# A change to a kernel

A Trainium2 kernel in raw Bass. Each change is traced through the code before it is run; then its result is given, and at the end why.

## The inputs

From the reference program:

~~~python
D_MODEL = 1024
BATCH = 1
SEQ = 512
DEPTH = 2
N_MIXERS = 4
D_FF = 2816
NORM_EPS = 1e-6
N_SUBLAYERS = 3
N_ADA = 3 * N_SUBLAYERS
POOL_WINDOWS = (2, 4, 8, 16)
POOL_GROUP = D_MODEL // len(POOL_WINDOWS)
POOL_MAX_W = max(POOL_WINDOWS)
FOX_HEADS = 16
FOX_HEAD_DIM = D_MODEL // FOX_HEADS
FOX_BLOCK = 128
S5_GROUP = 16
S5_GROUPS = D_MODEL // S5_GROUP
S5_STATE = 64
S5_DT_MIN = 1e-3
S5_DT_MAX = 1e-1
CONV_WIDTH = 3
LAYERS_PER_MIXER = tuple(len(range(m, DEPTH, N_MIXERS)) for m in range(N_MIXERS))
HEAD_DIM = 64
A_HEADS = 8
B_HEADS = 4
DILATED_CONFIGS = ((128, 1), (512, 4), (2048, 16))
MAX_WINDOW = 2048
Q_BLOCK = 128
A_WIDTH = A_HEADS * HEAD_DIM
B_QK_WIDTH = B_HEADS * 2 * HEAD_DIM
B_V_WIDTH = B_HEADS * 2 * HEAD_DIM
ATTN_IN = 3 * A_WIDTH + 2 * B_QK_WIDTH + B_V_WIDTH
ATTN_OUT = A_WIDTH + B_V_WIDTH
ATTN_SPLITS = (A_WIDTH, 2 * A_WIDTH, 3 * A_WIDTH, 3 * A_WIDTH + B_QK_WIDTH, 3 * A_WIDTH + 2 * B_QK_WIDTH)
LRU_WIDTH = D_MODEL
LRU_BLOCKS = 8
def setup_inputs(seed=0):
    out = dict(first_inputs(seed))
    for name, value in second_inputs(seed + 1).items():
        if name != "x":
            out[name + "_2"] = value
    return out
def setup_inputs(seed=0):
    import zlib
    import numpy as np
    out = dict(_drawn_inputs(seed))
    spreads = {}
    factors = {'norm_g': 3.893,
     'pool_scale': 3.228,
     'fox_q_gain': 8.0,
     'fox_k_gain': 8.0,
     'attn_norm_2': 3.626,
     'a_q_norm_2': 32.708,
     'a_k_norm_2': 40.372,
     'b_q_norm_2': 7.292,
     'b_k_norm_2': 7.352,
     'b_sub_norm_2': 157.857,
     'b_lam_q1_2': 32.448,
     'b_lam_k1_2': 200.0,
     'rec_norm_2': 20.439,
     'rec_conv_b_2': 13.783,
     'rec_gate_a_b_2': 58.646,
     'rec_gate_x_b_2': 57.278,
     'ffn_norm_2': 18.45,
     'ffn_conv_b_2': 31.924}
    for name, (base, spread) in spreads.items():
        noise = np.random.default_rng([zlib.crc32(name.encode()), seed]).standard_normal(out[name].shape)
        drawn = base * np.exp(spread * noise) if base else spread * noise
        out[name] = __import__('jax').numpy.asarray(drawn.astype(out[name].dtype))
    for name, factor in factors.items():
        out[name] = (out[name] * factor).astype(out[name].dtype)
    return out
~~~

## The kernel

This version passes the check below. Parts that the changes do not touch are left out, as marked.

~~~python
from contextlib import ExitStack
import numpy as np
import concourse.bass as bass
from concourse import mybir
F32, F32R, BF16, I32 = mybir.dt.float32, mybir.dt.float32r, mybir.dt.bfloat16, mybir.dt.int32
ALU = mybir.AluOpType
ACT = mybir.ActivationFunctionType
S, D, KT = 512, 1024, 8
DFF, FFN2 = 2816, 3072
NSUB = 6
ADA = 3 * D
EPS = 1e-6
RING = 4
# ... lines 14 to 16 left out
SEG = [0, 128, 384, 768, 1280]
# ... lines 18 to 26 left out
COL, NCOL = {}, 0
for _n, _w in _COLS:
    COL[_n] = NCOL
# ... lines 30 to 53 left out
        st = dict(f, kind=kind, **at)
        plan.append(st)
        add = dict(c=0, g=0, n=0, x=0, e=0, cv=0, q=0, a=0, o=0)
# ... lines 57 to 82 left out
    for st, after in zip(plan, plan[1:] + [None]):
# ... lines 84 to 87 left out
def build(nc, A, out, upto=None):
    plan, NCH = make_plan(upto)
    ctx = ExitStack()
    with ctx:
        def sb(name, shape, dt=F32, at=None):
            return (at or ctx).enter_context(nc.sbuf_tensor(name, shape, dt))
        def sem(name):
            return ctx.enter_context(nc.semaphore(name))
# ... lines 96 to 99 left out
        HH = sb("HH", [128, KT, S], F32R)
        HL = sb("HL", [128, KT, S], F32R)
        with ExitStack() as hidden:
            AH = sb("AH", [128, 12, S], F32R, hidden)
            AL = sb("AL", [128, 12, S], F32R, hidden)
# ... lines 105 to 107 left out
        with ExitStack() as temps:
            WK = sb("WK", [128, 4, S], F32, temps)
            SG = sb("SG", [128, 2, S], F32, temps)
            PR = sb("PR", [128, 2, S], F32, temps)
            HT = sb("HT", [128, 2, S], F32, temps)
# ... lines 113 to 116 left out
        TB = sb("TB", [128, 2, 1280])
        par = sb("par", [128, NCOL])
# ... lines 119 to 127 left out
        sp4 = sb("sp4", [128, 8, KT])
# ... lines 129 to 136 left out
        XIN = QB.rearrange("p k t -> p (k t)").rearrange("p (a c) -> p a c", a=4)
        ADA0 = arena[:, 4096:12288].rearrange("p (a c) -> p a c", a=4)
        OT = acc[:, 0, 0:1024].rearrange("p (s q w) -> p s q w", s=2, q=4)
        OTMP = acc[:, 0, 1024:1536].rearrange("p (q w) -> p q w", q=4)
        acc_tiles = acc[:, :, :].rearrange("p a c -> p (a c)").rearrange("p (k t) -> p k t", k=12)
        spare_tiles = piece[:, :, :].rearrange("p a c -> p (a c)").rearrange("p (k t) -> p k t", k=3)
        def lru_r(t):
            o = (4096 if t < 4 else 10240) + 512 * (t % 4)
            return arena[:, o:o + 512]
# ... lines 146 to 152 stand in the diff
        def gelu_at(i):
            return acc_tiles[:, 8:12, :] if i == 0 else WK[:, :, :]
        PS = [ctx.enter_context(nc.psum_tensor(f"PS{i}", [128, 4, 512], F32)) for i in range(2)]
        def attend_bank(b, g):
            return PS[(g + b // 4) % 2][:, b % 4, :]
        negcum = nc.dram_tensor("negcum", (HEADS, S), F32, kind="Internal").ap()
        raw_full = [sem(f"raw_full{r}") for r in range(RING)]
        hi_done, lo_done, chunk_used, bank_free = sem("hi_done"), sem("lo_done"), sem("chunk_used"), sem("bank_free")
        par_in, x_in, const_done = sem("par_in"), sem("x_in"), sem("const_done")
        ada0_in = [sem(f"ada0_in{i}") for i in range(4)]
        piece_in = [sem("piece_in0"), sem("piece_in1")]
        cond_done, ada0_step, ada_ready, ada_sum, gate_read, pool_step = (sem("cond_done"), sem("ada0_step"), sem("ada_ready"),
                                                               sem("ada_sum"), sem("gate_read"), sem("pool_step"))
        xt_done, x_ready, sq_ready, sq_added, sq_used, root_ready, rb_ready = (sem("xt_done"), sem("x_ready"), sem("sq_ready"), sem("sq_added"),
                                                                     sem("sq_used"), sem("root_ready"), sem("rb_ready"))
        ht_done, hh_done, h_ready, vec_step, act_step = (sem("ht_done"), sem("hh_done"), sem("h_ready"),
                                                         sem("vec_step"), sem("act_step"))
        gate_act, act_hi, a_ready, conv_base, tap_done, prod = (sem("gate_act"), sem("act_hi"), sem("a_ready"),
                                                                sem("conv_base"), sem("tap_done"), sem("prod"))
        qk_square, qk_stat, qk_var, qk_root, qk_done, v_half = (sem("qk_square"), sem("qk_stat"), sem("qk_var"),
                                                        sem("qk_root"), sem("qk_done"), sem("v_half"))
        f_neg, f_exp, cum_done, cum_out = sem("f_neg"), sem("f_exp"), sem("cum_done"), sem("cum_out")
        bias_in = [sem("bias_in0"), sem("bias_in1")]
        score_done, s_ready, p_ready, tr_done, pt_act, pt_vec = (sem("score_done"), sem("s_ready"), sem("p_ready"),
                                                                 sem("tr_done"), sem("pt_act"), sem("pt_vec"))
        pv_done, pv_read, sub_normed, o_turned, o_hi, o_ready = (sem("pv_done"), sem("pv_read"), sem("sub_normed"), sem("o_turned"), sem("o_hi"),
                                                    sem("o_ready"))
        lam_dot, lam_exp, sp_neg, sp_exp = sem("lam_dot"), sem("lam_exp"), sem("sp_neg"), sem("sp_exp")
# ... lines 181 to 189 stand in the diff
            c = COL[name] + i
            return par[:, c:c + n]
        def attn_scales(fox):
            return [0, 0, 1, 1] if fox else [2, 3, 4, 5]
        def qk_dst(fox, i):
            if fox:
                return (QB if i < 2 else KB)[:, 4 * (i % 2):4 * (i % 2) + 4, :]
            return (QB if i % 2 == 0 else KB)[:, 4 * (i // 2):4 * (i // 2) + 4, :]
        block = ctx.enter_context(nc.Block())
        @block.sync
        def _(sp):
            sp.dma_start(par[:, :], A["params"]).then_inc(par_in, 16)
# ... lines 202 to 227 left out
        def _(pl):
# ... lines 229 to 243 left out
            for m, (s, k, c, n) in enumerate(pieces):
# ... lines 245 to 254 left out
                if k == KT - 1 and c + n == ADA:
                    pl.wait_ge(pool_step, 2 * m + 2)
                    pl.sem_inc(ada_ready, 1)
                if m + 2 < len(pieces):
                    load_piece(m + 2)
            for st in plan:
                if st["kind"] == "attend":
                    if st["fox"]:
                        pl.wait_ge(cum_done, 1)
                        pl.dma_start(negcum, HT[0:HEADS, 0, :]).then_inc(cum_out, 16)
# ... lines 265 to 277 left out
                if st["kind"] == "rec":
                    for t in range(KT):
                        pl.wait_ge(rc_ready, t + 1)
                        if t >= 1:
                            pl.wait_ge(ix_done, 2 * t)
                        pl.tensor_tensor(lru_x, AH[:, t, :].bitcast(F32), AL[:, t, :].bitcast(F32), ALU.add)\
                            .then_inc(ix_done, 1)
                        pl.wait_ge(gates_done, 2 * t + 2)
                        pl.wait_ge(ix_done, 2 * t + 1)
                        pl.tensor_tensor(lru_i(t), lru_i(t), lru_x, ALU.mult).then_inc(ix_done, 1)
        @block.scalar
        def _(act):
            at = dict(split=0)
            F = nc.scalar.activation
            def split(c, dc=0):
                r = c % RING
                act.wait_ge(raw_full[r], dc * 4 + 16 * (c // RING + 1))
                if c >= RING:
                    act.wait_ge(chunk_used, dc + (c + 1 - RING))
                F(wh[:, r, :], raw[:, r, :], ACT.Copy).then_inc(hi_done, 1)
            def split_until(n):
                while at["split"] < min(n, NCH):
                    split(at["split"])
                    at["split"] += 1
# ... lines 302 to 339 left out
            def hidden_group(st, e, g, c_end, cv, j, dt, it):
# ... lines 341 to 343 left out
                else:
                    for t in range(4):
                        col = COL["ffnconv"] + ((st["conv"] * 12 + j) * 4 + t) * 4
# ... lines 347 to 354 left out
                if st["conv"] is None:
                    act.wait_ge(bank_free, g + 1 + it * 2)
# ... lines 357 to 359 left out
                F(dst, PR[:, :, :], ACT.Copy).then_inc(act_hi, 1)
            for st in plan:
                kind, c, g = st["kind"], st["c"], st["g"]
                if kind == "norm":
                    n = st["n"]
                    for k in range(KT):
                        if k < 7:
                            act.wait_ge(ht_done, 7 * n + k + 1)
                        else:
                            act.wait_ge(bank_free, g + 1)
                        if st["pool"]:
                            if k >= 2:
                                act.wait_ge(pool_out, k - 1)
                            F(PADS[:, k % 2, 16:16 + S], HT[:, k % 2, :], ACT.Identity,
                              bias=mod[:, st["s"], k:k + 1]).then_inc(pad_done, 1)
                            act.wait_ge(pool_out, k + 1)
                            F(HH[:, k, :], PR[:, k % 2, :], ACT.Copy).then_inc(hh_done, 1)
                        elif st["s"] is not None:
                            F(HH[:, k, :], HT[:, k % 2, :], ACT.Identity,
                              bias=mod[:, st["s"], k:k + 1]).then_inc(hh_done, 1)
                        else:
                            F(HH[:, k, :], HT[:, k % 2, :], ACT.Copy).then_inc(hh_done, 1)
# ... lines 382 to 412 left out
                elif kind == "attproj":
                    if st["fox"]:
                        split_until(c + 1 + RING)
                        act.wait_ge(f_neg, 1)
                        F(WK[0:HEADS, 1, :], WK[0:HEADS, 0, :], ACT.Exp).then_inc(f_exp, 1)
                        act.wait_ge(cum_done, 1)
                        c, g = c + 1, g + 1
                    for i in range(4):
                        c_end = c + 4
                        split_until(c_end + RING)
                        act.wait_ge(chunk_used, c_end)
                        dst = qk_dst(st["fox"], i)
                        q = st["q"] + i
                        for t in range(4):
                            F(dst[:, t, :], PS[g % 2][:, t, :], ACT.Copy).then_inc(act_step, 1)
                            if t == 0 and i > 0:
                                act.wait_ge(qk_done, 2 * q)
                            F(WK[:, t, :], PS[g % 2][:, t, :], ACT.Square).then_inc(qk_square, 1)
                        for p in range(2):
                            if p == 0:
                                act.wait_ge(qk_var, q + 1)
                            else:
                                act.wait_ge(bank_free, g + 1)
                            F(PR[:, :, :], SG[:, :, :], ACT.Abs_reciprocal_sqrt).then_inc(qk_root, 1)
# ... lines 437 to 443 left out
                    act.wait_ge(chunk_used, c + 8)
                    F(VB[:, 2:4, 512:1024], PS[(g + 1) % 2][:, 2:4, :], ACT.Copy).then_inc(v_half, 1)
                    split_until(c + 8 + RING)
                elif kind == "attend":
                    a0 = st["a"]
                    for i in range(HEADS + 4):
                        a = a0 + i
                        if i >= 5 and i % 2 == 1:
                            pair = (i - 5) // 2
                            act.wait_ge(o_turned, a0 // 2 + pair + 1)
                            scale = 1.0 if (st["fox"] or pair < 4) else gains[:, 6:7]
                            F(HH[:, pair, :], attend_bank(3, g), ACT.Copy, scale=scale).then_inc(o_hi, 1)
                        if 1 <= i < HEADS:
                            head_exp(a, i)
                        if 1 <= i <= HEADS:
                            act.wait_ge(tr_done, 3 * (a - 1) + 1)
                            if i >= 2 or a0 > 0:
                                act.wait_ge(pv_done, a - 1)
# ... lines 462 to 517 stand in the diff
                    split_until(RING)
        @block.vector
        def _(dve):
            at = dict(split=0, step=0)
            TT, TS, STT = nc.vector.tensor_tensor, nc.vector.tensor_scalar, nc.vector.scalar_tensor_tensor
            def link(ins):
                at["step"] += 1
                ins.then_inc(vec_step, 1)
                dve.wait_ge(vec_step, at["step"])
            def split(c, dc=0):
                r = c % RING
                dve.wait_ge(hi_done, dc + (c + 1))
                TT(wl[:, r, :], raw[:, r, :], wh[:, r, :].bitcast(F32), ALU.subtract).then_inc(lo_done, 1)
            def split_until(n):
                while at["split"] < min(n, NCH):
                    split(at["split"])
                    at["split"] += 1
            def rsqrt(y, v, t, last=None):
                link(TS(y.bitcast(I32), v.bitcast(I32), -0.5, RSQRT_SEED, ALU.mult, ALU.add))
                for i in range(3):
                    link(TT(t, v, y, ALU.mult))
                    link(STT(t, t, -0.5, y, ALU.mult, ALU.mult))
                    ins = STT(y, t, 1.5, y, ALU.add, ALU.mult)
                    if i == 2 and last is not None:
                        ins.then_inc(last, 1)
                    else:
                        link(ins)
            def log1p_half(w, e, z, p):
                link(TS(z, e, 2.0, None, ALU.add))
# ... lines 547 to 555 left out
            dve.sem_inc(a_ready, 1)
            link(TS(sp4[:, 0, :], P("aparam", 0, KT), -1.0, None, ALU.mult))
            link(TS(sp4[:, 6, :], sp4[:, 0, :], 0.0, None, ALU.max))
            TT(sp4[:, 0, :], sp4[:, 0, :], P("aparam", 0, KT), ALU.min).then_inc(sp_neg, 1)
# ... lines 560 to 575 left out
            def add_out(st, g, c_end, first, gate):
                dve.wait_ge(chunk_used, c_end)
                for t in range(4):
                    k = first + t
                    x, p = X[:, k, :], PS[g % 2][:, t, :]
                    if gate is None:
                        ins = TT(x, p, x, ALU.add)
                    else:
                        ins = STT(x, p, gate[:, k:k + 1], x, ALU.mult, ALU.add)
                    ins.then_inc(x_ready if t < 3 else bank_free, 1)
            def add_square(nm, k):
# ... lines 587 to 589 left out
                TT(WK[:, SUM_SLOT, :], WK[:, SUM_SLOT, :], WK[:, (k - 1) % 2, :], ALU.add).then_inc(sq_added, 1)
            def modulation(nm, i, g=None):
# ... lines 592 to 596 left out
                else:
                    gate = mod[:, s, 16:24]
                    half = 1.0 if s % 3 == 1 else 0.5
# ... lines 600 to 603 left out
                if g is not None:
                    dve.sem_inc(gate_read, 1)
            def tilewise_tail(st, c, g, nt, gate):
                nm = st["next"]
                for t in range(4):
                    split_until(c + chunks_to(nt, t) + RING - 1)
                    dve.wait_ge(chunk_used, c + chunks_to(nt, t))
                    k = 4 + t
                    x, p = X[:, k, :], PS[g % 2][:, t, :]
                    if gate is None:
                        ins = TT(x, p, x, ALU.add)
                    else:
                        ins = STT(x, p, gate[:, k:k + 1], x, ALU.mult, ALU.add)
                    ins.then_inc(x_ready if t < 3 else bank_free, 1)
# ... lines 618 to 626 left out
            def head_scores(a, i, fox, g):
# ... lines 628 to 630 left out
                for bk, qts in ((0, (0, 2)), (1, (1,)), (2, (3,))):
                    dve.wait_ge(score_done, 3 * a + bk + 1)
                    for qt in qts:
                        w, o = 128 * (qt + 1), (128 if qt == 2 else 0)
                        bias = TB[:, a % 2, 0:w] if fox else TB[:, a % 2, SEG[qt]:SEG[qt + 1]]
# ... lines 636 to 638 left out
            def hidden_group(st, e, g, cv, j, dt, it):
# ... lines 640 to 643 left out
                else:
                    for tap in (1, 0):
                        sh = 2 - tap
                        for t in range(4):
                            col = COL["ffnconv"] + ((st["conv"] * 12 + j) * 4 + t) * 4 + tap
# ... lines 649 to 651 left out
                            ins = STT(y, PS[g % 2][:, t, 0:S - sh], w, y, ALU.mult, ALU.add)
# ... lines 653 to 662 left out
            for st in plan:
# ... lines 664 to 681 left out
                elif kind == "norm":
# ... lines 683 to 689 left out
                    def finish_tile(k):
                        if st["pool"]:
# ... lines 692 to 694 left out
                            src, lo, sh, i = pad, 0, 1, 0
                            while sh < w:
# ... lines 697 to 699 left out
                                src, sh, i = dst, sh * 2, i + 1
# ... lines 701 to 765 left out
                elif kind == "attproj":
                    if st["fox"]:
                        split_until(c + 1 + RING)
                        dve.wait_ge(chunk_used, c + 1)
                        z, e_, w, m = (WK[0:HEADS, i, :] for i in (0, 1, 2, 3))
                        p, zz, mn = SG[0:HEADS, 0, :], SG[0:HEADS, 1, :], PR[0:HEADS, 0, :]
                        TS(mn, PS[g % 2][0:HEADS, 0, :], P("bf")[0:HEADS, :], None, ALU.add).then_inc(bank_free, 1)
                        dve.wait_ge(bank_free, g + 1)
                        link(TS(w, mn, -1.0, None, ALU.mult))
                        TT(z, w, mn, ALU.min).then_inc(f_neg, 1)
# ... lines 776 to 779 left out
                        nc.vector.tensor_tensor_scan(HT[0:HEADS, 0, :], ones[0:HEADS, 0:1].broadcast_to((HEADS, S)), p,
                                                     0.0, ALU.mult, ALU.subtract).then_inc(cum_done, 1)
                        c, g = c + 1, g + 1
                    for i in range(4):
# ... lines 784 to 788 left out
                        for p in range(2):
                            dve.wait_ge(qk_stat, 4 * q + 2 * p + 2)
                            TS(SG[:, :, :], PS[g % 2][:, 2 * p:2 * p + 2, :], 1.0 / HD, EPS, ALU.mult, ALU.add)\
                                .then_inc(qk_var if p == 0 else bank_free, 1)
# ... lines 793 to 798 left out
                            STT(d, d, gain, t, ALU.mult, ALU.mult).then_inc(qk_done, 1)
# ... lines 800 to 802 left out
                    dve.wait_ge(chunk_used, c + 4)
                    nc.vector.tensor_copy(VB[:, :, 0:512], PS[g % 2][:, :, :]).then_inc(bank_free, 1)
# ... lines 805 to 807 left out
                    dve.wait_ge(chunk_used, c + 8)
                    nc.vector.tensor_copy(VB[:, 0:2, 512:1024], PS[(g + 1) % 2][:, 0:2, :]).then_inc(v_half, 1)
                    dve.wait_ge(v_half, 2 if st["fox"] else 4)
                    dve.sem_inc(bank_free, 1)
                    split_until(c + 8 + RING)
                elif kind == "attend":
                    a0, fox = st["a"], st["fox"]
                    for i in range(HEADS + 4):
# ... lines 816 to 818 left out
                        if i >= 5 and i % 2 == 1:
# ... lines 820 to 822 left out
                            if fox or pair < 4:
                                ins = TT(HL[:, pair, :], attend_bank(3, g), hh, ALU.subtract)
                            else:
                                ins = STT(HL[:, pair, :], attend_bank(3, g), gains[:, 6:7], hh, ALU.mult, ALU.subtract)
                            ins.then_inc(o_ready if pair < KT - 1 else bank_free, 1)
# ... lines 828 to 830 left out
                        if 0 <= h < HEADS:
# ... lines 832 to 838 left out
                            if wide and h % 2:
                                link(TS(rz[:, 0, :], rz[:, 0, :], lam[:, 5:6], None, ALU.mult))
# ... lines 841 to 844 left out
                            if wide and h % 2:
                                TT(OTMP, pv, rb, ALU.mult).then_inc(pv_read, 1)
                                dve.wait_ge(pv_read, b + 1)
                                link(TT(o, o, OTMP, ALU.add))
                            else:
                                TT(o, pv, rb, ALU.mult).then_inc(pv_read, 1)
# ... lines 851 to 856 left out
                        if wide and h % 2 and h < HEADS:
                            for qt in range(4):
                                nc.vector.tensor_tensor_reduce(OTMP[:, qt, :], ot[:, qt, :], ot[:, qt, :], 1.0, 0.0,
                                                               ALU.mult, ALU.add, st4[:, 3, qt:qt + 1]).then_inc(vec_step, 1)
                            at["step"] += 4
                            dve.wait_ge(vec_step, at["step"])
                            link(TS(st4[:, 4, :], st4[:, 3, :], 1.0 / 128, EPS, ALU.mult, ALU.add))
                            rsqrt(st4[:, 3, :], st4[:, 4, :], st4[:, 5, :])
                            TT(ot, ot, st4[:, 3, :].unsqueeze(2).broadcast_to((128, 4, 128)), ALU.mult)\
# ... lines 866 to 925 stand in the diff
                        nc.vector.tensor_copy(XIN[:, a, :].rearrange("p (b c) -> p b c", b=2),
                                              PS[(g + a // 2) % 2][:, 2 * (a % 2):2 * (a % 2) + 2, :]).then_inc(out_rows, 1)
        @block.tensor
        def _(pe):
            MM = nc.tensor.matmul
            def unit(c, half, g, operands, first, last, dc=0, swap=False, width=4):
                r = c % RING
                if half == 0:
                    pe.wait_ge(lo_done, dc + (c + 1))
                for j in range(width):
                    o = PS[g % 2][:, j, :]
                    xh, xl = operands(j)
                    if swap:
                        w = slice(512 * half, 512 * half + 512)
                        trio = ((xh, wh[:, r, w]), (xh, wl[:, r, w]), (xl, wh[:, r, w]))
                    else:
                        w = slice(512 * half + 128 * j, 512 * half + 128 * j + 128)
                        trio = ((wh[:, r, w], xh), (wh[:, r, w], xl), (wl[:, r, w], xh))
                    for i, (l, x) in enumerate(trio):
                        mm = MM(o, l, x, start=(first and i == 0), stop=(last and i == 2))
                if half == 1:
                    mm.then_inc(chunk_used, 1)
            def group(c, g, n, tiles, ready=None, inserts=None, dc=0, dg=0, swap=False):
                if g >= 2:
                    pe.wait_ge(bank_free, dg + (g - 1))
                for k in range(n):
                    if ready:
                        for s_, v in ready(k):
                            pe.wait_ge(s_, v)
                    unit(c + k // 2, k % 2, g, lambda j: tiles(k, j), k == 0, k == n - 1, dc, swap)
                    if inserts and k in inserts:
                        inserts[k]()
# ... lines 958 to 978 left out
            def tilewise(st, c, g, nt, operand):
                nm = st["next"]
                pe.wait_ge(bank_free, g - 1)
                for b in range(4 * nt):
                    j, k, r = b // nt, b % nt, (c + b // 8) % RING
                    if b % 8 == 0:
                        pe.wait_ge(lo_done, c + b // 8 + 1)
                    if nm and b == (2 * nt if nt > 2 else 4 * nt - 1):
                        pe.wait_ge(bank_free, nm["g"] - 1)
                        if nm["s"] is not None:
                            ada_sums(nm, 0, 16)
                    if nm and nt > 2 and b == 4 * nt - 2:
                        square_sums(nm, SUM_SLOT)
                    xh, xl = operand(j, k)
                    w = slice(128 * (b % 8), 128 * (b % 8) + 128)
                    for i, (l, x) in enumerate(((wh[:, r, w], xh), (wh[:, r, w], xl), (wl[:, r, w], xh))):
                        mm = MM(PS[g % 2][:, j, :], l, x, start=(k == 0 and i == 0), stop=(k == nt - 1 and i == 2))
                    if b % 8 == 7:
                        mm.then_inc(chunk_used, 1)
                if nm and nt == 2:
                    square_sums(nm, SUM_SLOT)
# ... lines 1000 to 1012 left out
            def h_tile(k, j):
# ... lines 1014 to 1018 left out
            for st in plan:
                kind, c, g, n = st["kind"], st["c"], st["g"], st["n"]
                h_ready_at = lambda k: [(h_ready, 8 * n - 8 + k + 1)]
# ... lines 1022 to 1028 left out
                elif kind == "norm":
                    ps, s = PS[g % 2], st["s"]
                    if s == 0:
                        pe.wait_ge(bank_free, g - 1)
# ... lines 1033 to 1074 left out
                elif kind == "attproj":
                    q, pend = st["q"], []
                    def stat(gq, t, idx):
                        def go():
                            pe.wait_ge(qk_square, idx + 1)
                            MM(PS[gq % 2][:, t, :], bones[:, :], WK[:, t, :], start=True, stop=True).then_inc(qk_stat, 1)
                        return go
                    if st["fox"]:
                        pe.wait_ge(bank_free, g - 1)
# ... lines 1084 to 1092 left out
                        mm.then_inc(chunk_used, 1)
                        c, g = c + 1, g + 1
                    inserts = None
                    for i in range(6):
# ... lines 1097 to 1100 left out
                        else:
                            if i == 5:
                                def first_scores(fox=st["fox"], g=g, q=st["q"]):
                                    pe.wait_ge(bank_free, g)
# ... lines 1105 to 1111 left out
                elif kind == "attend":
                    a0, fox = st["a"], st["fox"]
                    pe.wait_ge(bank_free, g)
                    blocks = [(qt, kt) for qt in QORDER for kt in range(qt + 1)]
                    for i in range(HEADS + 3):
# ... lines 1117 to 1120 left out
                        if 2 <= i <= HEADS + 1:
# ... lines 1122 to 1124 left out
                            col = 512 + 128 * ((h - 8) // 2) if wide else 64 * h
# ... lines 1126 to 1146 left out
                        if i >= 4 and i % 2 == 0:
# ... lines 1148 to 1152 left out
                            if pair >= 1:
                                pe.wait_ge(o_ready, st["o"] + pair)
# ... lines 1155 to 1158 left out
                elif kind == "project":
                    if st["src"] == "attend":
                        ga = g - 1
                        def ready(k):
                            if k == KT - 1:
                                return [(bank_free, ga + 1)]
                            return [(o_ready, st["o"] - (KT - 1) + k + 1)]
                    else:
                        def ready(k):
                            return [(o_ready, st["o"] - KT + k + 1)]
# ... lines 1169 to 1187 stand in the diff
                        for k in range(KT):
                            mm = nc.tensor.transpose(
                                PS[(g + a // 2) % 2][:, 2 * (a % 2) + k // 4, 128 * (k % 4):128 * (k % 4) + 128],
                                X[:, k, 128 * a:128 * a + 128], ident[:, :])
                        mm.then_inc(xt_done, 1)
def _pack(inp):
    f = {k: np.asarray(v) for k, v in inp.items()}
    units = []
    def rows(w, k):
        return w[128 * k:128 * k + 128]
    def dense(w, cols):
        for c in cols:
            for k in range(w.shape[0] // 128):
                units.append(rows(w, k)[:, c:c + 512])
    def tilewise(w, c):
        nk = w.shape[0] // 128
        blocks = [rows(w, k)[:, c + 128 * j:c + 128 * j + 128] for j in range(4) for k in range(nk)]
        for i in range(0, len(blocks), 4):
            units.append(np.concatenate(blocks[i:i + 4], 1))
    def project(w):
        dense(w, (0,))
        tilewise(w, 512)
    def ffn(w_in, w_out, halves):
        width, g0, k0 = w_in.shape[1] // 2, 0, 0
        for ng, nt in halves:
            for g in range(g0, g0 + ng):
                for k in range(KT):
                    a = 256 * g
                    units.append(np.concatenate([rows(w_in, k)[:, a:a + 256],
                                                 rows(w_in, k)[:, width + a:width + a + 256]], 1))
            part = w_out[128 * k0:128 * (k0 + nt)]
            dense(part, (0,))
            if k0:
                tilewise(part, 512)
            else:
                dense(part, (512,))
            g0, k0 = g0 + ng, k0 + nt
# ... lines 1225 to 1228 left out
    for k in range(2):
        units.append(np.concatenate([rows(pw[0], k), rows(pw[1], k)], 1))
    tilewise(np.concatenate([pw[2], pw[3]], 1), 0)
    ffn(wi[0, 1], wo[0, 1], h1)
    ffn(wi[1, 0], wo[1, 0], h1)
    forget = np.zeros((128, KT, 128), np.float32)
    forget[:, :, :HEADS] = fx[:, 3 * D:].reshape(KT, 128, HEADS).transpose(1, 0, 2)
    units += [forget.reshape(128, 1024)[:, :512], forget.reshape(128, 1024)[:, 512:]]
    dense(fx, range(0, 3 * D, 512))
    project(f["fox_w_o"][0])
    ffn(wi[1, 1], wo[1, 1], h1)
# ... lines 1240 to 1250 stand in the diff
    stream = np.empty((n, 128, 1024), np.float32)
    for i, u in enumerate(units):
        stream[i // 2, :, 512 * (i % 2):512 * (i % 2) + 512] = u
    par = np.zeros((128, NCOL), np.float32)
    def put(name, a):
        a = np.asarray(a)
        par[:a.shape[0], COL[name]:COL[name] + a.shape[1]] = a
    def cols(v):
        return np.asarray(v).reshape(-1, 128).T
# ... lines 1260 to 1266 left out
    for n_, k_ in (("fq", "fox_q_gain"), ("fk", "fox_k_gain"), ("aq", "a_q_norm_2"), ("ak", "a_k_norm_2"),
                   ("bq", "b_q_norm_2"), ("bk", "b_k_norm_2")):
        put(n_, cols(np.tile(f[k_][0], 2)))
    put("bsub", cols(f["b_sub_norm_2"]))
    put("bf", f["fox_b_f"].T)
    for layer in range(2):
        w = np.concatenate([f["ffn_conv_w_2"][layer], f["ffn_conv_b_2"][layer][None]], 0)
        w = w.reshape(4, 2, 12, 2, 128)
        w = w.transpose(4, 2, 1, 3, 0).reshape(128, 12 * 4 * 4)
        par[:, COL["ffnconv"] + layer * 192:COL["ffnconv"] + layer * 192 + 192] = w
    w = np.concatenate([f["rec_conv_w_2"][0], f["rec_conv_b_2"]], 0).reshape(5, KT, 128)
    put("recconv", w.transpose(2, 1, 0).reshape(128, KT * 5))
    gb = np.stack([f["rec_gate_a_b_2"][0], f["rec_gate_x_b_2"][0]]).reshape(2, KT, 128)
# ... lines 1280 to 1314 left out
~~~

## The check

Each version is built for the chip and then run in the instruction-level simulator with its race detector on. The run must end, and the outputs must be finite and agree with the reference within bounds. A version can fail by a data race, a semaphore race, a deadlock, NaN or inf, wrong values, a read of memory that it has not written, or a refusal by the build. The simulator fills memory that was never written with NaN and refuses most reads of bytes that still belong to an earlier tile. The race detector takes semaphore waits and drains, with what follows from them, as order. Queue order serves between TensorE's matmuls and transposes, except in the row-tile case below; on another engine it does not order a compute instruction's write after an earlier compute instruction's read, whatever the distance. It also counts as data races, when nothing orders them, two engines on one PSUM bank and 32-partition quadrant, reads included; two matmuls from different row tiles of one tiling mode into one bank and quadrant; and two Pool instructions in which different Q7 cores both read or both write the same 16 partitions, the cores being counted from each operand's start partition. A wait on an engine's compute instruction covers its earlier compute instructions. Most reads of SBUF or PSUM bytes last written under another tensor's name are refused, padding included.

## Change 1, to the kernel above

~~~diff
--- before.py
+++ after.py
@@ -146,7 +146,7 @@
         def lru_i(t):
             return acc_tiles[:, t, :]
         def lru_t(t):
-            return WK[:, t, :] if t < 4 else SG[:, t - 4, :] if t < 6 else PR[:, t - 6, :]
+            return (SG if t % 4 < 2 else PR)[:, t % 2, :]
         def lru_a(t):
             return spare_tiles[:, t % 2, :]
         lru_x = spare_tiles[:, 2, :]
@@ -181,9 +181,10 @@
         pad_done, pool_out = sem("pad_done"), sem("pool_out")
         rc_base, rc_tap, rc_hi, rc_ready, gelu_done = (sem("rc_base"), sem("rc_tap"), sem("rc_hi"), sem("rc_ready"),
                                                        sem("gelu_done"))
-        gates_done, tanh_done, exp_done, t_read, root_done, ix_done, y_done, y_hi = (sem("gates_done"), sem("tanh_done"), sem("exp_done"),
-                                                        sem("t_read"), sem("root_done"), sem("ix_done"),
-                                                        sem("y_done"), sem("y_hi"))
+        rc_conv, gates_done, tanh_done, exp_done, t_read = (sem("rc_conv"), sem("gates_done"), sem("tanh_done"),
+                                                            sem("exp_done"), sem("t_read"))
+        root_done, ix_done, y_prod, y_done, y_hi = (sem("root_done"), sem("ix_done"), sem("y_prod"),
+                                                    sem("y_done"), sem("y_hi"))
         gelu_ready = sem("gelu_ready")
         out_rows, out_done = sem("out_rows"), sem("out_done")
         def P(name, i=0, n=1):
@@ -462,56 +463,66 @@
                             F(PTS[:, 0:4, :], attend_bank(4, g), ACT.Copy).then_inc(pt_act, 1)
                 elif kind == "rec":
                     c0, g0 = c, g
-                    for i in range(2):
-                        split_until(c + 4 + RING)
-                        act.wait_ge(chunk_used, c + 4)
-                        for t in range(4):
-                            col = COL["recconv"] + (4 * i + t) * 5
-                            if t == 0 and i == 1:
-                                act.wait_ge(rc_ready, 4)
-                            F(WK[:, t, :], PS[g % 2][:, t, :], ACT.Identity, bias=par[:, col + 4:col + 5],
-                              scale=par[:, col + 3:col + 4]).then_inc(rc_base, 1)
-                        act.wait_ge(bank_free, g + 1)
-                        for t in range(4):
-                            F(AH[:, 4 * i + t, :], WK[:, t, :], ACT.Copy).then_inc(rc_hi, 1)
-                        c, g = c + 4, g + 1
-                    for i in range(4):
-                        split_until(c0 + 8 + RING + min(i, 2))
-                        act.wait_ge(chunk_used, c0 + 8 + i // 2 + 1)
-                        for t in (2 * i, 2 * i + 1):
-                            b = 2 * (t % 2)
-                            F(lru_r(t), PS[g % 2][:, b, :], ACT.Sigmoid, bias=P("gbias", 2 * t)).then_inc(gates_done, 1)
-                            F(lru_i(t), PS[g % 2][:, b + 1, :], ACT.Sigmoid, bias=P("gbias", 2 * t + 1))\
-                                .then_inc(gates_done, 1)
-                        act.wait_ge(gates_done, 4 * (i + 1))
+                    def rec_base(t):
+                        col = COL["recconv"] + t * 5
+                        F(WK[:, t % 4, :], PS[(g0 + t // 4) % 2][:, t % 4, :], ACT.Identity, bias=par[:, col + 4:col + 5],
+                          scale=par[:, col + 3:col + 4]).then_inc(rc_base, 1)
+                    def rec_hi(t):
+                        act.wait_ge(rc_conv, t + 1)
+                        F(AH[:, t, :], WK[:, t % 4, :], ACT.Copy).then_inc(rc_hi, 1)
+                    split_until(c + 4 + RING)
+                    act.wait_ge(chunk_used, c + 4)
+                    for t in range(4):
+                        rec_base(t)
+                    for t in range(4):
+                        rec_hi(t)
+                    for t in range(4, KT):
+                        split_until(c + 4 + 2 * (t - 3) + RING - 1)
+                        act.wait_ge(chunk_used, c + 4 + 2 * (t - 3))
+                        act.wait_ge(rc_ready, t - 3)
+                        rec_base(t)
+                        rec_hi(t)
+                    g += 2
+                    for h in range(2):
+                        cg, tiles = c0 + 8 + 5 * h, range(4 * h, 4 * h + 4)
+                        for i in range(2):
+                            split_until(cg + RING + i)
+                            act.wait_ge(chunk_used, cg + 1)
+                            for t in tiles[2 * i:2 * i + 2]:
+                                b = 2 * (t % 2)
+                                F(lru_r(t), PS[g % 2][:, b, :], ACT.Sigmoid, bias=P("gbias", 2 * t)).then_inc(gates_done, 1)
+                                F(lru_i(t), PS[g % 2][:, b + 1, :], ACT.Sigmoid, bias=P("gbias", 2 * t + 1))\
+                                    .then_inc(gates_done, 1)
+                            act.wait_ge(gates_done, 8 * h + 4 * (i + 1))
+                            act.sem_inc(bank_free, 1)
+                            g += 1
+                        for t in tiles:
+                            if h == 1:
+                                act.wait_ge(y_done, t - 3)
+                            F(lru_t(t), lru_r(t), ACT.Tanh, scale=sp4[:, 7, t:t + 1]).then_inc(tanh_done, 1)
+                        split_until(cg + 1 + RING + 1)
+                        for t in tiles:
+                            act.wait_ge(tanh_done, t + 1)
+                            F(lru_r(t), lru_r(t), ACT.Exp, scale=sp4[:, 5, t:t + 1]).then_inc(exp_done, 1)
+                        for t in tiles:
+                            split_until(cg + 1 + RING + 1 + t % 4 // 2)
+                            act.wait_ge(t_read, t + 1)
+                            F(lru_t(t), lru_t(t), ACT.Sqrt).then_inc(root_done, 1)
+                        split_until(cg + 5 + RING - 1)
+                        act.wait_ge(chunk_used, cg + 5)
+                        if h == 1:
+                            for t in range(4):
+                                act.wait_ge(y_done, t + 1)
+                                act.wait_ge(y_prod, t + 1)
+                                F(HH[:, t, :], gelu_at(0)[:, t, :], ACT.Copy).then_inc(y_hi, 1)
+                        F(gelu_at(h), PS[g % 2][:, :, :], ACT.Gelu_apprx_tanh).then_inc(gelu_ready, 1)
+                        act.wait_ge(gelu_ready, h + 1)
                         act.sem_inc(bank_free, 1)
+                        split_until(cg + 5 + RING)
                         g += 1
-                    for t in range(KT):
-                        F(lru_t(t), lru_r(t), ACT.Tanh, scale=sp4[:, 7, t:t + 1]).then_inc(tanh_done, 1)
-                    split_until(c0 + 10 + RING + 1)
-                    for t in range(KT):
-                        act.wait_ge(tanh_done, t + 1)
-                        F(lru_r(t), lru_r(t), ACT.Exp, scale=sp4[:, 5, t:t + 1]).then_inc(exp_done, 1)
-                    for t in range(KT):
-                        if t < 4:
-                            split_until(c0 + 10 + RING + 2 + t // 2)
-                        act.wait_ge(t_read, t + 1)
-                        F(lru_t(t), lru_t(t), ACT.Sqrt).then_inc(root_done, 1)
-                    c = c0 + 10
-                    for i in range(2):
-                        c += 4
-                        split_until(c + RING - 1)
-                        act.wait_ge(chunk_used, c)
-                        if i == 1:
-                            act.wait_ge(y_done, 4)
-                        F(gelu_at(i), PS[g % 2][:, :, :], ACT.Gelu_apprx_tanh).then_inc(gelu_ready, 1)
-                        act.wait_ge(gelu_ready, i + 1)
-                        act.sem_inc(bank_free, 1)
-                        split_until(c + RING)
-                        g += 1
-                    for t in range(KT):
-                        act.wait_ge(y_done, KT + t + 1)
-                        F(HH[:, t, :], HT[:, t % 2, :], ACT.Copy).then_inc(y_hi, 1)
+                    for t in range(4, KT):
+                        act.wait_ge(y_prod, t + 1)
+                        F(HH[:, t, :], gelu_at(1)[:, t - 4, :], ACT.Copy).then_inc(y_hi, 1)
                 elif kind == "start":
                     for k in range(KT):
                         square(st["next"], k)
@@ -866,60 +877,72 @@
                                 .then_inc(sub_normed, 1)
                 elif kind == "rec":
                     c0 = c
-                    for i in range(2):
-                        c += 4
-                        split_until(c + RING)
+                    def y_lo(tiles):
+                        for t in tiles:
+                            dve.wait_ge(y_hi, t + 1)
+                            TT(HL[:, t, :], gelu_at(t // 4)[:, t % 4, :], HH[:, t, :].bitcast(F32), ALU.subtract)\
+                                .then_inc(o_ready, 1)
+                    def rec_tap(t, tap):
+                        sh, col = 3 - tap, COL["recconv"] + t * 5 + tap
+                        if tap == 2:
+                            dve.wait_ge(rc_base, t + 1)
+                        else:
+                            dve.wait_ge(rc_tap, (4 * (1 - tap) + t + 1) if t < 4 else 2 * t + 1 + (1 - tap))
+                        y = WK[:, t % 4, sh:S]
+                        STT(y, PS[(g0 + t // 4) % 2][:, t % 4, 0:S - sh], par[:, col:col + 1], y, ALU.mult, ALU.add)\
+                            .then_inc(rc_tap if tap else rc_conv, 1)
+                    def rec_lo(t):
+                        dve.wait_ge(rc_hi, t + 1)
+                        TT(AL[:, t, :], WK[:, t % 4, :], AH[:, t, :].bitcast(F32), ALU.subtract).then_inc(rc_ready, 1)
+                    g0 = g
+                    split_until(c + 4 + RING)
+                    for tap in (2, 1, 0):
+                        for t in range(4):
+                            rec_tap(t, tap)
+                    dve.wait_ge(rc_conv, 4)
+                    dve.sem_inc(bank_free, 1)
+                    for t in range(4):
+                        rec_lo(t)
+                    for t in range(4, KT):
+                        split_until(c + 4 + 2 * (t - 3) + RING - 1)
                         for tap in (2, 1, 0):
-                            sh = 3 - tap
-                            for t in range(4):
-                                col = COL["recconv"] + (4 * i + t) * 5 + tap
-                                if tap == 2:
-                                    dve.wait_ge(rc_base, 4 * i + t + 1)
-                                else:
-                                    dve.wait_ge(rc_tap, 8 * i + 4 * (1 - tap) + t + 1)
-                                y = WK[:, t, sh:S]
-                                ins = STT(y, PS[g % 2][:, t, 0:S - sh], par[:, col:col + 1], y, ALU.mult, ALU.add)
-                                if tap:
-                                    ins.then_inc(rc_tap, 1)
-                                elif t == 3:
-                                    ins.then_inc(bank_free, 1)
+                            rec_tap(t, tap)
+                        if t == KT - 1:
+                            dve.wait_ge(rc_conv, KT)
+                            dve.sem_inc(bank_free, 1)
+                        rec_lo(t)
+                    for h in range(2):
+                        cg = c0 + 8 + 5 * h
+                        split_until(cg + 1 + RING)
+                        for t in range(4 * h, 4 * h + 5):
+                            if t < 4 * h + 4:
+                                split_until(cg + 1 + RING + 1 + t % 4 // 2)
+                                dve.wait_ge(exp_done, t + 1)
+                                if t >= 2:
+                                    dve.wait_ge(y_done, t - 1)
+                                STT(lru_a(t), lru_r(t), 1.0, lru_t(t), ALU.add, ALU.mult).then_inc(t_read, 1)
+                                dve.wait_ge(t_read, t + 1)
+                                link(TS(lru_a(t), lru_a(t), -1.0, 1.0, ALU.mult, ALU.add))
+                            if t > 4 * h:
+                                u = t - 1
+                                dve.wait_ge(root_done, u + 1)
+                                link(STT(lru_r(u), lru_r(u), 1.0, lru_t(u), ALU.add, ALU.mult))
+                                dve.wait_ge(ix_done, 2 * u + 2)
+                                link(TT(lru_r(u), lru_r(u), lru_i(u), ALU.mult))
+                                nc.vector.tensor_tensor_scan(lru_i(u), lru_a(u), lru_r(u), 0.0, ALU.mult, ALU.add)\
+                                    .then_inc(y_done, 1)
+                        split_until(cg + 5 + RING - 1)
+                        if h == 1:
+                            y_lo(range(4))
+                            split_until(cg + 5 + RING)
                         for t in range(4):
-                            dve.wait_ge(rc_hi, 4 * i + t + 1)
-                            TT(AL[:, 4 * i + t, :], WK[:, t, :], AH[:, 4 * i + t, :].bitcast(F32), ALU.subtract)\
-                                .then_inc(rc_ready, 1)
-                        g += 1
-                    split_until(c0 + 10 + RING + 1)
-                    for t in range(KT + 1):
-                        if t < KT:
-                            if t in (2, 4):
-                                split_until(c0 + 10 + RING + 1 + t // 2)
-                            dve.wait_ge(exp_done, t + 1)
-                            if t >= 2:
-                                dve.wait_ge(y_done, t - 1)
-                            STT(lru_a(t), lru_r(t), 1.0, lru_t(t), ALU.add, ALU.mult).then_inc(t_read, 1)
-                            dve.wait_ge(t_read, t + 1)
-                            link(TS(lru_a(t), lru_a(t), -1.0, 1.0, ALU.mult, ALU.add))
-                        if t >= 1:
-                            u = t - 1
-                            dve.wait_ge(root_done, u + 1)
-                            link(STT(lru_r(u), lru_r(u), 1.0, lru_t(u), ALU.add, ALU.mult))
-                            dve.wait_ge(ix_done, 2 * u + 2)
-                            link(TT(lru_r(u), lru_r(u), lru_i(u), ALU.mult))
-                            nc.vector.tensor_tensor_scan(lru_i(u), lru_a(u), lru_r(u), 0.0, ALU.mult, ALU.add)\
-                                .then_inc(y_done, 1)
-                    g += 4
-                    split_until(c0 + 10 + RING + 4)
-                    split_until(c0 + 18 + RING - 1)
-                    for t in range(KT):
-                        dve.wait_ge(gelu_ready, t // 4 + 1)
-                        if t >= 2:
-                            dve.wait_ge(y_hi, t - 1)
-                        else:
-                            dve.wait_ge(y_done, KT)
-                        TT(HT[:, t % 2, :], lru_i(t), gelu_at(t // 4)[:, t % 4, :], ALU.mult).then_inc(y_done, 1)
-                        dve.wait_ge(y_hi, t + 1)
-                        TT(HL[:, t, :], HT[:, t % 2, :], HH[:, t, :].bitcast(F32), ALU.subtract).then_inc(o_ready, 1)
-                    split_until(c0 + 18 + RING)
+                            dve.wait_ge(gelu_ready, h + 1)
+                            dve.wait_ge(y_done, 4 * h + t + 1)
+                            gel = gelu_at(h)[:, t, :]
+                            TT(gel, lru_i(4 * h + t), gel, ALU.mult).then_inc(y_prod, 1)
+                        if h == 0:
+                            split_until(cg + 5 + RING)
+                    y_lo(range(4, KT))
                 elif kind == "finish":
                     for a in range(4):
                         dve.wait_ge(xt_done, KT + a + 1)
@@ -1169,19 +1192,18 @@
                     group(c, g, KT, h_tile, ready)
                     tilewise(st, c + 4, g + 1, KT, lambda j, k: (HH[:, k, :], HL[:, k, :]))
                 elif kind == "rec":
-                    for i in range(2):
-                        group(c, g, KT, h_tile, h_ready_at if i == 0 else None)
-                        c, g = c + 4, g + 1
-                    for i in range(4):
-                        pe.wait_ge(bank_free, g - 1)
-                        pe.wait_ge(rc_ready, 2 * i + 2)
-                        unit(c + i // 2, i % 2, g, lambda j, i=i: (AH[:, 2 * i + j // 2, :], AL[:, 2 * i + j // 2, :]),
-                             True, True)
-                        g += 1
-                    c += 2
-                    for i in range(2):
-                        group(c, g, KT, h_tile)
-                        c, g = c + 4, g + 1
+                    group(c, g, KT, h_tile, h_ready_at)
+                    tilewise(st, c + 4, g + 1, KT, lambda j, k: (HH[:, k, :], HL[:, k, :]))
+                    c, g = c + 8, g + 2
+                    for h in range(2):
+                        for i in range(2):
+                            pe.wait_ge(bank_free, g - 1)
+                            pe.wait_ge(rc_ready, 4 * h + 2 * i + 2)
+                            unit(c, i, g, lambda j, b=4 * h + 2 * i: (AH[:, b + j // 2, :], AL[:, b + j // 2, :]),
+                                 True, True)
+                            g += 1
+                        group(c + 1, g, KT, h_tile)
+                        c, g = c + 5, g + 1
                 elif kind == "finish":
                     pe.wait_ge(bank_free, g)
                     for a in range(4):
@@ -1240,11 +1262,13 @@
     dense(f["attn_w_in_2"][0], (0, 512, 1536, 2048, 1024, 2560))
     project(f["attn_w_out_2"][0])
     ffn(f["ffn_w_up_2"][0], f["ffn_w_down_2"][0], h2)
-    dense(f["rec_w_in_2"][0], (1024, 1536))
+    dense(f["rec_w_in_2"][0], (1024,))
+    tilewise(f["rec_w_in_2"][0], 1536)
     ga, gx = f["rec_gate_a_w_2"][0], f["rec_gate_x_w_2"][0]
-    for i in range(4):
-        units.append(np.concatenate([ga[2 * i], gx[2 * i], ga[2 * i + 1], gx[2 * i + 1]], 1))
-    dense(f["rec_w_in_2"][0], (0, 512))
+    for half in range(2):
+        for i in (2 * half, 2 * half + 1):
+            units.append(np.concatenate([ga[2 * i], gx[2 * i], ga[2 * i + 1], gx[2 * i + 1]], 1))
+        dense(f["rec_w_in_2"][0], (512 * half,))
     project(f["rec_w_out_2"][0])
     ffn(f["ffn_w_up_2"][1], f["ffn_w_down_2"][1], h2)
     n = len(units) // 2
~~~

### Trace

1. The hunks, in order.
   - `lru_t`: moves from WK/SG/PR to four slots in SG and PR, reused by t and t+4.
   - Semaphores: `rc_conv` and `y_prod` added; the others are redeclared.
   - ACT `rec`: the conv runs tile by tile for t = 4..7 with waits on `chunk_used`. Gates, tanh, exp, sqrt and gelu run in two halves with `cg = c0 + 8 + 5 * h`. `HH` is written from the gelu buffers.
   - DVE `rec`: `rec_tap`, `rec_lo` and `y_lo` helpers, halves to match, and products made in place in `gelu_at(h)`.
   - PE `rec`: one `group`, one `tilewise`, then per half two gate units and one `group`.
   - `_pack`: columns from 1536 are packed tilewise; gate blocks and gelu columns are interleaved by half.

2. `lru_t`: slots are SG0, SG1, PR0, PR1 for t = 0..3 and the same again for 4..7. Does Tanh for t = 4 overwrite SG0 while DVE still reads it? ACT has `act.wait_ge(y_done, t - 3)`, so t = 4 waits for 1 and t = 7 for 4. `y_done` is now raised only by the scan of u, and the last read of `lru_t(u)` is a linked STT before that scan. Closed.

3. Semaphore targets of the taps. For t < 4, tap 2 raises `rc_tap` to 4 and tap 1 raises it to 8; the waits are t + 1 and 4 + t + 1. For t = 4, tap 2 makes 9 and tap 1 waits for 2*4 + 1 = 9; tap 1 makes 10 and tap 0 waits for 10. For t = 7 the waits are 15 and 16, which match. `rec_hi(t)` waits for `rc_conv` at t + 1. `rec_base(4)` reuses WK[0] after `rc_ready` at 1, and the `rec_lo(0)` that raised it had waited for `rc_hi`, so both old readers are past. Closed.

4. Packing against PE. `project` already pairs `dense` with `tilewise`. A stream chunk holds two 512-wide units, so 1024 columns, or eight 128-column blocks. `tilewise` packs `4 * nk` blocks; with nk = 8 that is 32 blocks, 8 units, 4 chunks. The gate units of a half fill one chunk, and its gelu columns fill four. Per half that is 5 chunks, in agreement with `c + 5` and `cg`. The total is 4 + 4 + 5 + 5 = 18, as before. Closed.

5. When does PE raise `chunk_used` in the new `tilewise`? With nt = KT = 8, `j, k, r = b // nt, b % nt, (c + b // 8) % RING`, so column tile j uses exactly chunk c0 + 4 + j. `if b % 8 == 7: mm.then_inc(chunk_used, 1)` then gives:
   - tile 4 complete: `chunk_used` = c0 + 5
   - tile 5: c0 + 6
   - tile 6: c0 + 7
   - tile 7: c0 + 8

   ACT, whose `c` is still c0 here, has `act.wait_ge(chunk_used, c + 4 + 2 * (t - 3))`. That asks for c0 + 6, c0 + 8, c0 + 10 and c0 + 12 for t = 4, 5, 6, 7. The step is two chunks per tile where PE uses one. For t = 4 and 5 the wait is late but harmless. Can c0 + 10 be reached before ACT gets past t = 6?

6. PE after `tilewise`, with G the group number of the first conv group. `chunk_used` is c0 + 8.
   - Gate unit h = 0, i = 0 has g = G + 2: it waits for `bank_free` at G + 1. DVE gives this with `dve.wait_ge(rc_conv, 4)` and `dve.sem_inc(bank_free, 1)`. It also waits for `rc_ready` at 2, met by the first four tiles. Its chunk c0 + 8 is split at ACT's t = 4, by `split_until(c0 + 9)`. It runs as half 0, and `if half == 1: mm.then_inc(chunk_used, 1)` raises nothing.
   - Gate unit i = 1 has g = G + 3: `pe.wait_ge(bank_free, g - 1)` asks for G + 2. That increment belongs to the tilewise group G + 1, and DVE makes it only under `if t == KT - 1:` after `dve.wait_ge(rc_conv, KT)`.

   So `chunk_used` stays at c0 + 8 until DVE finishes the convolution of tile 7.

7. Does DVE reach that increment? `rec_tap(6, 2)` waits for `rc_base` at 7 and `rec_tap(7, 2)` for 8. Those come from ACT's `rec_base(6)` and `rec_base(7)`, behind ACT's t = 6 waits. The cycle is: ACT at t = 6 needs `chunk_used` past c0 + 8; PE needs `bank_free` at G + 2; DVE needs ACT's bases for tiles 6 and 7.

8. Might some other increment break the cycle? ACT's first `act.sem_inc(bank_free, 1)` in this stage comes in the gate loop, after the t loop. DVE's only earlier one in the stage is the one that gave G + 1. The Pool code for `rec` raises only `ix_done`. No printed line supplies the missing count.

9. Where ACT stops exactly. At t = 5, `split_until(c0 + 11)` last splits chunk c0 + 10, which needs `chunk_used` at c0 + 7; the wait for c0 + 8 is then met. At t = 6, `split_until(c + 4 + 2 * (t - 3) + RING - 1)` is `split_until(c0 + 13)`. Chunk c0 + 11 needs c0 + 8, met. Chunk c0 + 12 needs `chunk_used` at c0 + 12 + 1 - 4 = c0 + 9 through `act.wait_ge(chunk_used, dc + (c + 1 - RING))`, which is not met. ACT therefore stops inside the split, before even its own wait for c0 + 10. DVE has the same formula, `split_until(c + 4 + 2 * (t - 3) + RING - 1)`, and stops at t = 6 on `hi_done` for chunk c0 + 12.

10. Remaining places, briefly. `gelu_at(1)` is WK, written in half 1 after ACT waits for `chunk_used` at cg + 1. The gate units of that half wait for `rc_ready` at 6 and 8, so the last conv reader of WK is ordered before it. `HH[:, t, :]` for t < 4 is overwritten after `act.wait_ge(chunk_used, cg + 5)`, when PE's last read of the old HH is over; `y_lo` writes HL after `y_hi`, which follows from the same wait. The products in `gelu_at(h)` wait for `gelu_ready` and `y_done`, and ACT copies them after `y_prod`. The contents of `h_tile` and of the `next` assignment are left out. None of these places comes before the stall.

11. Could a race come earlier within the convolution? PE writes tiles 6 and 7 in banks 2 and 3 while ACT and DVE read bank 0. The Trainium skill's PSUM page puts the collision at one bank and one quadrant, so different banks are clean. ACT and DVE on one bank are ordered by `rc_base`. Gate unit i = 0 writes the other PSUM tensor after `bank_free` at G + 1. None found.

12. Forecast: the `rec` stage stalls on every schedule. ACT stops at t = 6, waiting for `chunk_used` at c0 + 9; PE stops at gate unit i = 1, waiting for `bank_free` at G + 2; DVE stops waiting for ACT's split. The doubled chunk step for tiles 4 to 7 is the cause, and the run ends in a deadlock.

Verdict before the run: it deadlocks (chance of passing: 3 in 100).

### Result

The version deadlocked.

~~~text
DeadlockException: Deadlock detected!
simulate(): machine quiescent with 16 timeline(s) still parked — deadlock:
  core 0 I-1272: parked on SemWait { wait: SyncWait { sync_type: semaphore, id: 177, ant_name: Some("gates_done"), wait_mode: sem_ge_imm, wait_value: Some(2), wait_reg: None }, receive_overhead_ns: 8 }
  core 0 I-18391: parked on SemWait { wait: SyncWait { sync_type: semaphore, id: 107, ant_name: Some("bank_free"), wait_mode: sem_ge_imm, wait_value: Some(110), wait_reg: None }, receive_overhead_ns: 12 }
  core 0 I-20036: parked on SemWait { wait: SyncWait { sync_type: semaphore, id: 105, ant_name: Some("lo_done"), wait_mode: sem_ge_reg, wait_value: None, wait_reg: Some("SP_tmp_78") }, receive_overhead_ns: 0 }
  core 0 I-3950: parked on SemWait { wait: SyncWait { sync_type: semaphore, id: 106, ant_name: Some("chunk_used"), wait_mode: sem_ge_imm, wait_value: Some(412), wait_reg: None }, receive_overhead_ns: 8 }
  core 0 I-8180: parked on SemWait { wait: SyncWait { sync_type: semaphore, id: 104, ant_name: Some("hi_done"), wait_mode: sem_ge_imm, wait_value: Some(416), wait_reg: None }, receive_overhead_ns: 7 }
[cut]
~~~

## Trying a fix

Steps 5 to 9 found it. `chunk_used` 412 and `hi_done` 416 fit c0 + 9 and c0 + 13 with c0 = 403; `bank_free` 110 fits G + 2. All three lines with the doubled chunk step, two on ACT and one on DVE, must advance one chunk per tile.

~~~diff
--- before.py
+++ after.py
@@ -478,6 +478,6 @@
                         rec_hi(t)
                     for t in range(4, KT):
-                        split_until(c + 4 + 2 * (t - 3) + RING - 1)
-                        act.wait_ge(chunk_used, c + 4 + 2 * (t - 3))
+                        split_until(c + t + RING)
+                        act.wait_ge(chunk_used, c + t + 1)
                         act.wait_ge(rc_ready, t - 3)
                         rec_base(t)
@@ -905,5 +905,5 @@
                         rec_lo(t)
                     for t in range(4, KT):
-                        split_until(c + 4 + 2 * (t - 3) + RING - 1)
+                        split_until(c + t + RING)
                         for tap in (2, 1, 0):
                             rec_tap(t, tap)
~~~

For t = 7 the last split, chunk c0 + 10, needs `chunk_used` at c0 + 7, and the base waits for c0 + 8; PE's `tilewise` supplies both before the gate units. DVE then raises `bank_free` to G + 2. Chunk c0 + 8 is still split at t = 5, and c0 + 11 before the first gates. The main risk is a fault in the later halves, which never ran; their printed counts and slot reuses balance, so a pass is likely. Chance of passing: 88 in 100.

The patched version passed the check.

The run confirms the one-chunk step and that no later fault shows in the simulator; the patched version was not run on a chip. The patch cures the fault and keeps the change whole, though chunk c0 + 8 is now split at t = 5, not at t = 4. "must advance one chunk per tile" is too wide: step 5 found t = 4 and 5 harmless. The DVE hunk was not run alone.

## Why change 1 failed

The rule comes from PE's `tilewise`: `chunk_used` rises when `b % 8 == 7`, so with `nt` = 8 each column tile uses one chunk, and no wait or split that DVE's increment to G + 2 depends on may need more than c0 + 8, which is all that PE reaches before its wait for that increment. Before the change, ACT waited once per group, for c + 4, which PE reached without needing anything from that group's convolution.

A chip would hang too (not run): the waits are unsatisfiable on any schedule, and the Trainium skill's page on debugging hangs names that as a cause.

The trace in hindsight. The forecast was right, and by the real cause. Step 5 found the doubled chunk step, and step 9 decided where it bites: inside the split, before ACT's own wait. The message agrees with both, and with step 6's target. Step 10's places were not reached in the failing run. Step 11's accesses were: the base and tap reads of tiles 0 to 5, PE's writes of tiles 6 and 7 and gate unit i = 0 come before the stall, and the message reports only the deadlock. The patched version contains the lines of both steps, with earlier `chunk_used` waits for tiles 4 to 7, and ran clean, which settles them for the simulator only. The contents of `h_tile`, which step 10 marks as left out, do not bear on the cycle. The `next` assignment, also left out, could: `tilewise` has a further `bank_free` wait where the stage has a `next`. The patched run, with the same `tilewise`, shows no stall there.

To carry over. When a group that finished all its tiles at once becomes `tilewise`, recount chunks per tile from the PE loop, and check that every per-tile wait and every prefetch split stays within what PE can release before the first bank wait that depends on that wait or split.
